# A change to a kernel

A Trainium2 kernel in Tile. Each change is traced through the code before it is run; then its result is given, and at the end why.

## The inputs

From the reference program:

~~~python
D_MODEL = 1024
BATCH = 1
SEQ = 512
DEPTH = 2
N_A_LAYERS = DEPTH // 2
N_B_LAYERS = DEPTH - N_A_LAYERS
HEAD_DIM = 64
MIX_WIDTH = D_MODEL
MEM_HEADS = 4
MEM_WIDTH = MEM_HEADS * HEAD_DIM
MAIN_WIDTH = MIX_WIDTH - MEM_WIDTH
CHUNK = 128
A_GROUPS = 6
A_GROUP_DIM = MAIN_WIDTH // A_GROUPS
FOX_HEADS = MAIN_WIDTH // HEAD_DIM
Q_BLOCK = 128
N_MEM = 256
D_FF = -(-8 * D_MODEL // (3 * 256)) * 256
RMS_EPS = 1e-6
LN_EPS = 1e-5
FORGET_BIAS = 4.0
kernel_name = "yoco_gmlp_fox_memory_hybrid"
_drawn_inputs = setup_inputs
def setup_inputs(seed: int = 0) -> dict:
    key = jax.random.key(seed)
    ks = jax.random.split(key, 24)
    f32 = jnp.float32
    def dense(k, shape, fan_in):
        return jax.random.normal(k, shape, f32) * (fan_in ** -0.5)
    def gain(k, shape):
        return 1.0 + 0.05 * jax.random.normal(k, shape, f32)
    x = jax.random.normal(ks[0], (BATCH, SEQ, D_MODEL), f32)
    mem = jax.random.normal(ks[1], (BATCH, N_MEM, D_MODEL), f32)
    w_shared_kv = jnp.concatenate([
        dense(ks[19], (D_MODEL, 2 * MAIN_WIDTH), D_MODEL),
        0.1 * dense(ks[20], (D_MODEL, FOX_HEADS), D_MODEL)], axis=-1)
    return {
        'x': x,
        'mem': mem,
        'ln_mix_pre': gain(ks[2], (DEPTH, D_MODEL)),
        'ln_mix_post': gain(ks[3], (DEPTH, D_MODEL)),
        'ln_ffn_pre': gain(ks[4], (DEPTH, D_MODEL)),
        'ln_ffn_post': gain(ks[5], (DEPTH, D_MODEL)),
        'ln_mem': gain(ks[6], (DEPTH, D_MODEL)),
        'w_mem_kv': dense(ks[7], (DEPTH, D_MODEL, 2 * MEM_WIDTH), D_MODEL),
        'w_out': dense(ks[8], (DEPTH, MIX_WIDTH, D_MODEL), MIX_WIDTH),
        'w_ffn_gate': dense(ks[9], (DEPTH, D_MODEL, D_FF), D_MODEL),
        'w_ffn_up': dense(ks[10], (DEPTH, D_MODEL, D_FF), D_MODEL),
        'w_ffn_down': dense(ks[11], (DEPTH, D_FF, D_MODEL), D_FF),
        'w_in_a': dense(ks[12], (N_A_LAYERS, D_MODEL, 2 * MAIN_WIDTH + MEM_WIDTH), D_MODEL),
        'w_spatial': dense(ks[13], (N_A_LAYERS, A_GROUPS, CHUNK, CHUNK), CHUNK),
        'b_spatial': 1.0 + 0.05 * jax.random.normal(ks[14], (N_A_LAYERS, A_GROUPS, CHUNK), f32),
        'ln_v_g': gain(ks[15], (N_A_LAYERS, MAIN_WIDTH)),
        'ln_v_b': 0.02 * jax.random.normal(ks[16], (N_A_LAYERS, MAIN_WIDTH), f32),
        'ln_shared': gain(ks[17], (D_MODEL,)),
        'w_shared_kv': w_shared_kv,
        'b_forget': FORGET_BIAS + 0.1 * jax.random.normal(ks[18], (FOX_HEADS,), f32),
        'w_in_b': dense(ks[21], (N_B_LAYERS, D_MODEL, MAIN_WIDTH + MEM_WIDTH), D_MODEL),
    }
def setup_inputs(seed=0):
    import zlib
    import numpy as np
    out = dict(_drawn_inputs(seed))
    spreads = {}
    factors = {'ln_mem': 5.18,
     'ln_v_b': 5.969,
     'b_forget': 28.472,
     'b_spatial': 2.788,
     'ln_v_g': 4.021,
     'ln_shared': 8.0}
    for name, (base, spread) in spreads.items():
        noise = np.random.default_rng([zlib.crc32(name.encode()), seed]).standard_normal(out[name].shape)
        drawn = base * np.exp(spread * noise) if base else spread * noise
        out[name] = jnp.asarray(drawn.astype(out[name].dtype))
    for name, factor in factors.items():
        out[name] = (out[name] * factor).astype(out[name].dtype)
    return out
~~~

## The kernel

This version passes the check below.

~~~python
from contextlib import ExitStack
import concourse.bass as bass
import concourse.tile as tile
from concourse import mybir
from concourse._compat import with_exitstack
F32 = mybir.dt.float32
F32R = mybir.dt.float32r
AF = mybir.ActivationFunctionType
ALU = mybir.AluOpType
AX = mybir.AxisListType
PSUM = bass.MemoryType.PSUM
P = 128
T = 512
D = 1024
KT = 8
TB = T // P
NMEM = 256
MAIN = 768
NG = 6
HID = 22
HEADS = 12
MH = 4
RMS_EPS = 1e-6
LN_EPS = 1e-5
NEG = -1.0e30
G_MIX_PRE, G_MIX_POST, G_FFN_PRE, G_FFN_POST, G_MEM, G_SHARED = 0, 2, 4, 6, 8, 10
HALVES = ((0, 256), (256, 512))
FULL = (0, 512)
ORDER = (6, 7, 0, 1, 2, 3, 4, 5)
@with_exitstack
def hybrid(ctx: ExitStack, tc: tile.TileContext, i: dict, out: bass.AP):
    nc = tc.nc
    cp = ctx.enter_context(tc.tile_pool(name="const", bufs=1))
    ap = ctx.enter_context(tc.tile_pool(name="acts", bufs=32))
    yp = ctx.enter_context(tc.tile_pool(name="plain", bufs=12))
    tp = ctx.enter_context(tc.tile_pool(name="temps", bufs=4))
    wp = ctx.enter_context(tc.tile_pool(name="weights", bufs=4))
    sp = ctx.enter_context(tc.tile_pool(name="small", bufs=8))
    pp = ctx.enter_context(tc.tile_pool(name="psum", bufs=3, space=PSUM))
    n_of = {}
    last_load = [None]
    def name(s):
        n_of[s] = n_of.get(s, 0) + 1
        return f"{s}_{n_of[s]}"
    def act(s, dt=F32R, shape=(P, T)):
        return ap.tile(list(shape), dt, tag="a", name=name(s))
    def plain(s, shape=(P, T), dt=F32):
        return yp.tile(list(shape), dt, tag="y", name=name(s))
    def prob(s, shape=(P, T)):
        return tp.tile(list(shape), F32, tag="p", name=name(s), bufs=6)
    def temp(s, shape=(P, T), tag="t", bufs=4, dt=F32):
        return tp.tile(list(shape), dt, tag=tag, name=name(s), bufs=bufs)
    def small(s, n=4, dt=F32):
        return sp.tile([P, n], dt, tag=f"s{n}", name=name(s))
    def ps(tag, shape=(P, T), s="ps"):
        return pp.tile(list(shape), F32, tag=tag, name=name(s), bufs=2 if tag == "tr" else 3)
    V, A, PE, G = nc.vector, nc.scalar, nc.tensor, nc.gpsimd
    gains = cp.tile([P, 11 * 8 + 8], F32, name="gains")
    nc.scalar.dma_start(gains, i["gains"])
    def gain(block, k):
        c = block * KT + k
        return gains[:, c : c + 1]
    ident = cp.tile([P, P], F32, name="ident")
    tmp = temp("ones")
    V.memset(tmp, 1.0)
    G.affine_select(out=ident, in_=tmp[:, :P], pattern=[[1, P]], compare_op=ALU.is_equal,
                    fill=0.0, base=0, channel_multiplier=-1)
    tri = cp.tile([P, T], F32R, name="tri")
    G.affine_select(out=tri, in_=tmp, pattern=[[1, T]], compare_op=ALU.is_ge,
                    fill=0.0, base=0, channel_multiplier=-1)
    ident_r = cp.tile([P, P], F32R, name="ident_r")
    V.tensor_copy(ident_r, ident)
    neg_f = temp("neg_f")
    V.memset(neg_f, 0.0)
    G.affine_select(out=neg_f[:, :P], in_=neg_f[:, :P], pattern=[[-1, P]], compare_op=ALU.is_ge,
                    fill=NEG, base=0, channel_multiplier=1)
    neg = cp.tile([P, P], F32R, name="neg")
    V.tensor_copy(neg, neg_f[:, :P])
    avg = cp.tile([P, 1], F32, name="avg")
    V.memset(avg, 1.0 / D)
    mhalf = cp.tile([P, 4], F32, name="mhalf")
    V.memset(mhalf, -0.5)
    def prepared(src, shape, eng=None):
        kt, w = shape
        n = kt * w
        raw = wp.tile([P, 1024], F32, tag="raw", name=name("raw"), bufs=2)
        dst = raw[:, :n].rearrange("p (a b) -> p a b", a=src.shape[1]) if len(src.shape) == 3 else raw[:, :n]
        last_load[0] = nc.sync.dma_start(dst, src)
        return weight_parts(raw, shape, eng)
    def weight_parts(raw, shape, eng=None):
        kt, w = shape
        n = kt * w
        hi = wp.tile([P, 1024], F32R, tag="hi", name=name("whi"))
        lo = wp.tile([P, 1024], F32R, tag="lo", name=name("wlo"))
        A.copy(hi[:, :n], raw[:, :n])
        (eng or V).tensor_sub(lo[:, :n], raw[:, :n], hi[:, :n])
        return [(hi[:, d : d + w], lo[:, d : d + w]) for d in range(0, n, w)]
    def mm3(o, w, x, start, stop):
        PE.matmul(o, w[0], x[0], start=start, stop=False)
        PE.matmul(o, w[0], x[1], start=False, stop=False)
        PE.matmul(o, w[1], x[0], start=False, stop=stop)
    def group(ws, xs, cols, tags, nk=KT, order=None, what="ps"):
        c0, c1 = cols
        outs = [ps(t, (P, c1 - c0), s=what) for t in tags]
        order = order or range(nk)
        for n, k in enumerate(order):
            for w, o in zip(ws, outs):
                mm3(o, w[k], (xs[k][0][:, c0:c1], xs[k][1][:, c0:c1]), n == 0, n == nk - 1)
        return outs
    def later(src_dst):
        with tc.issue_after(last_load[0].ins):
            for dst, src in src_dst:
                nc.sync.dma_start(dst, src)
    def split(src, hi, lo):
        A.copy(hi, src)
        V.tensor_sub(lo, src, hi)
    def scaled_parts(src, g, hi, lo):
        A.activation(hi, src, AF.Copy, scale=g)
        V.scalar_tensor_tensor(out=lo, in0=src, scalar=g, in1=hi, op0=ALU.mult, op1=ALU.subtract)
    def mean_cols(acc, tbs, st):
        for tb in tbs:
            PE.matmul(st[:, tb : tb + 1], acc[:, tb * P : (tb + 1) * P], avg, start=True, stop=True)
    def broadcast(r4, tbs, o, c0):
        for tb in tbs:
            PE.matmul(o[:, tb * P - c0 : (tb + 1) * P - c0], r4[:, tb : tb + 1].to_broadcast([P, P]),
                      ident, start=True, stop=True)
    def rsqrt(dst, src, n):
        G.tensor_tensor(out=dst, in0=src, in1=mhalf[:, :n], op=ALU.pow)
    class Norm:
        def __init__(self, s, width=T):
            self.acc = tp.tile([P, width], F32, tag="acc", name=name(f"acc_{s}"), bufs=2)
            self.r4 = small("r4")
            self.seen = {}
        def add(self, src, cols, eng=None):
            c0, c1 = cols
            if cols not in self.seen:
                self.seen[cols] = True
                A.activation(self.acc[:, c0:c1], src, AF.Square)
            else:
                sq = temp("sq", (P, 256), "sq", 3)
                A.activation(sq[:, : c1 - c0], src, AF.Square)
                (eng or G).tensor_add(self.acc[:, c0:c1], self.acc[:, c0:c1], sq[:, : c1 - c0])
        def finish(self, cols, extra=None):
            c0, c1 = cols
            tbs = range(c0 // P, c1 // P)
            t0, t1 = c0 // P, c1 // P
            st = ps("tr", (P, 4), s="st")
            mean_cols(self.acc, tbs, st)
            v = small("var")
            if extra is not None:
                e2 = small("e2")
                V.tensor_mul(e2[:, t0:t1], extra[:, t0:t1], extra[:, t0:t1])
                V.tensor_mul(v[:, t0:t1], st[:, t0:t1], e2[:, t0:t1])
                V.tensor_scalar_add(v[:, t0:t1], v[:, t0:t1], RMS_EPS)
            else:
                V.tensor_scalar_add(v[:, t0:t1], st[:, t0:t1], RMS_EPS)
            rsqrt(self.r4[:, t0:t1], v[:, t0:t1], t1 - t0)
            if extra is not None:
                V.tensor_mul(self.r4[:, t0:t1], self.r4[:, t0:t1], extra[:, t0:t1])
        def spread(self, cols, dst=None):
            c0, c1 = cols
            rb = ps("tr", (P, c1 - c0), s="rb")
            broadcast(self.r4, range(c0 // P, c1 // P), rb, c0)
            if dst is None:
                return rb
            V.tensor_copy(dst[:, c0:c1], rb)
    h = cp.tile([P, KT, T], F32, name="h")
    rbc = cp.tile([P, T], F32, name="rbc")
    def normed_parts(block, k, cols, hi, lo):
        c0, c1 = cols
        scaled_parts(h[:, k, c0:c1], gain(block, k), hi[:, c0:c1], lo[:, c0:c1])
    def parts(s):
        return [(act(f"{s}hi"), act(f"{s}lo")) for _ in range(KT)]
    mem_kv = []
    rmem = cp.tile([P, NMEM], F32, name="rmem")
    r4m = cp.tile([P, 2], F32, name="r4m")
    def load_mem():
        tiles = [plain("mem", (P, 2, NMEM)) for _ in range(KT // 2)]
        later([(t, i["mem"][:, 2 * k2 : 2 * k2 + 2, :]) for k2, t in enumerate(tiles)])
        return [tiles[k // 2][:, k % 2, :] for k in range(KT)]
    def mem_stats(memt):
        nm = Norm("mem", NMEM)
        for k in range(KT):
            nm.add(memt[k], (0, NMEM))
        nm.finish((0, NMEM))
        nm.spread((0, NMEM), rmem)
        V.tensor_copy(r4m, nm.r4[:, :2])
    def mem_project(layer, memt):
        xs = []
        for k in range(KT):
            t = act("mparts", shape=(P, 2, NMEM))
            scaled_parts(memt[k], gain(G_MEM + layer, k), t[:, 0, :], t[:, 1, :])
            xs.append((t[:, 0, :], t[:, 1, :]))
        keys = []
        for m in range(2):
            w = prepared(i["w_mem_k"][layer, m], (KT, P))
            [o] = group([w], xs, (0, NMEM), ["mm"])
            kf = temp("memk", (P, NMEM))
            V.tensor_mul(kf, o, rmem)
            hi = cp.tile([P, NMEM], F32R, tag=f"memk_hi{m}", name=f"memk_hi{layer}{m}")
            lo = cp.tile([P, NMEM], F32R, tag=f"memk_lo{m}", name=f"memk_lo{layer}{m}")
            split(kf, hi, lo)
            keys.append((hi, lo))
        vals = []
        ws = [prepared(i["w_mem_v"][layer, kh], (4, 256)) for kh in range(2)]
        for mt in range(2):
            o = ps("mm", (P, 256), s="memv")
            for k in range(KT):
                w = ws[k // 4][k % 4]
                mm3(o, (xs[k][0][:, mt * P : (mt + 1) * P], xs[k][1][:, mt * P : (mt + 1) * P]),
                    w, k == 0, k == KT - 1)
            vf = temp("memv", (P, 256))
            V.tensor_scalar_mul(vf, o, r4m[:, mt : mt + 1])
            hi = cp.tile([P, 2, 192], F32R, tag=f"memv_hi{mt}", name=f"memv_hi{layer}{mt}")
            lo = cp.tile([P, 2, 192], F32R, tag=f"memv_lo{mt}", name=f"memv_lo{layer}{mt}")
            value_parts(vf.rearrange("p (a b) -> p a b", a=2), hi, lo)
            vals.append((hi, lo))
        return keys, vals
    def value_parts(src, hi, lo):
        G.memset(hi[:, :, 64:128].bitcast(F32), 0.0)
        G.memset(lo[:, :, 64:128].bitcast(F32), 0.0)
        for j in range(2):
            s = src[:, :, j * 64 : (j + 1) * 64]
            a, b = hi[:, :, j * 128 : j * 128 + 64], lo[:, :, j * 128 : j * 128 + 64]
            A.copy(a, s)
            V.tensor_sub(b, s, a)
    def store(src, mixed, m):
        mixed[m] = act("mixedhi"), act("mixedlo")
        split(src, *mixed[m])
    class Softmax:
        def __init__(self):
            self.nmx, self.sm = small("nmx"), small("sm")
            self.p, self.tr = {}, {}
        def weigh(self, tb, lg, p):
            c = slice(tb, tb + 1)
            V.reduce_max(out=self.nmx[:, c], in_=lg, axis=AX.X, negate=True)
            A.activation(p, lg, AF.Exp, bias=self.nmx[:, c], accum_out=self.sm[:, c])
            self.p[tb] = p
        def norm(self, tb):
            c, p = slice(tb, tb + 1), self.p[tb]
            V.reciprocal(self.sm[:, c], self.sm[:, c])
            V.tensor_scalar_mul(p, p, self.sm[:, c])
        def turn(self, n, pieces):
            tr = ps("tr", s="tr")
            hi, lo = temp("pT", dt=F32R), temp("pT", dt=F32R)
            for at, src in enumerate(pieces):
                PE.transpose(tr[:, at * P : (at + 1) * P], src, ident)
            w = len(pieces) * P
            split(tr[:, :w], hi[:, :w], lo[:, :w])
            self.tr[n] = hi, lo
    class MemHead(Softmax):
        def __init__(self, layer, pr, j, q, shared, dst):
            super().__init__()
            self.kv, self.pr, self.j, self.q, self.shared, self.dst = mem_kv[layer], pr, j, q[pr], shared, dst
            self.blocks = (0, 1)
        def logits(self, tb):
            if tb % 2:
                self.two = prob("mp", (P, 2, NMEM))
            lg = ps("lg", (P, NMEM), s="mlg")
            r, c = slice(64 * self.j, 64 * self.j + 64), slice(tb * P, (tb + 1) * P)
            q, k = self.q, self.kv[0][self.pr]
            mm3(lg, (q[0][r, c], q[1][r, c]), (k[0][r, :], k[1][r, :]), True, True)
            self.weigh(tb, lg, self.two[:, tb % 2, :])
        def transpose(self, b):
            self.turn(b, [self.p[tb][:, b * P : (b + 1) * P] for tb in range(TB)])
        def values(self, b):
            if self.j == 0 and b == 0:
                self.shared.append(ps("lg", s="mo"))
            v = self.kv[1][b]
            c = slice(64 * self.j, 64 * self.j + 128)
            mm3(self.shared[0], (v[0][:, self.pr, c], v[1][:, self.pr, c]), self.tr[b],
                (self.j, b) == (0, 0), (self.j, b) == (1, 1))
            if (self.j, b) == (1, 1):
                store(self.shared[0], self.dst, 6 + self.pr)
    class FoxHead(Softmax):
        TURNS = ((0,), (1, 3), (2,))
        def __init__(self, pr, j, shared, pad, cL, cR, dst):
            super().__init__()
            self.pr, self.j, self.shared, self.pad, self.cL, self.cR, self.dst = pr, j, shared, pad, cL, cR, dst
            self.blocks = (0, 1, 2)
        def logits(self, tb):
            q, kk = self.shared["qk"]
            n_h = 2 * self.pr + self.j
            r = slice(64 * self.j, 64 * self.j + 64)
            p0, t3 = 32 * (n_h % 4), n_h // 4
            n = (tb + 1) * P
            c = slice(tb * P, n)
            lg = ps("mm" if tb == 0 else "lg", s="lg")
            PE.matmul(lg[:, :n], q[0][r, c], kk[0][r, :n], start=True, stop=False)
            PE.matmul(lg[:, :n], q[0][r, c], kk[1][r, :n], start=False, stop=False)
            PE.matmul(lg[:, :n], q[1][r, c], kk[0][r, :n], start=False, stop=False)
            PE.matmul(lg[:, :n], self.cL[t3][p0 : p0 + 12, c], self.cR[p0 : p0 + 12, :n], start=False,
                      stop=False, tile_position=(p0, 0))
            PE.matmul(lg[:, c], ident_r, neg, start=False, stop=True)
            if tb:
                self.room = prob("p")
            if tb == 2:
                self.beside = self.room
            at = 384 if tb == 0 else 0
            self.weigh(tb, lg[:, :n], (self.beside if tb == 0 else self.room)[:, at : at + n])
        def transpose(self, b):
            self.turn(b, [self.p[tb][:, sb * P : (sb + 1) * P] for sb in self.TURNS[b] for tb in range(sb, TB)])
        def values(self, b):
            if self.j == 0 and b == 0:
                self.shared["o"] = ps("mm", s="o")
            o, at = self.shared["o"], 0
            c = slice(64 * self.j, 64 * self.j + 128)
            for sb in self.TURNS[b]:
                n = T - sb * P
                x = tuple(t[:, at : at + n] for t in self.tr[b])
                mm3(o[:, sb * P :], (self.pad[0][:, sb, c], self.pad[1][:, sb, c]), x,
                    (self.j, sb) == (0, 0), (self.j, sb) == (1, 2))
                at += n
            if (self.j, b) == (1, 2):
                store(o, self.dst, self.pr)
    def attend(heads, before={}):
        prev = None
        for n, u in enumerate(list(heads) + [None]):
            if n in before:
                before[n]()
            r = prev
            for what in ("T0", "S3", "T1", "S2", "N3", "S1", "N2", "V0", "S0", "N1", "T2", "V1", "N0", "V2"):
                x = int(what[1])
                if what[0] in "SN":
                    if u:
                        (u.logits if what[0] == "S" else u.norm)(x)
                elif r and x in r.blocks:
                    (r.transpose if what[0] == "T" else r.values)(x)
            prev = u
    def mem_heads(layer, q, mixed):
        heads = []
        for pr in range(2):
            shared = []
            heads += [MemHead(layer, pr, j, q, shared, mixed) for j in range(2)]
        return heads
    def layer_a():
        a = parts("a")
        pre = Norm("x")
        wq = []
        for k in range(KT):
            nc.sync.dma_start(h[:, k, :], i["x"][:, k, :])
            normed_parts(G_MIX_PRE, k, FULL, *a[k])
            for c0, c1 in HALVES:
                pre.add(h[:, k, c0:c1], (c0, c1))
            if k in (1, 5):
                wq.append(prepared(i["w_a_q"][len(wq)], (KT, P)))
        for cols in HALVES:
            pre.finish(cols)
            pre.spread(cols, rbc)
        with tc.tile_pool(name="sgu", bufs=1) as lp:
            lng = lp.tile([P, MAIN], F32, name="lng")
            lnb = lp.tile([P, MAIN], F32, name="lnb")
            bsp = lp.tile([P, NG, P], F32, name="bsp")
            q = [scaled_queries(group([w], a, FULL, ["mm"])[0], rbc) for w in wq]
            memt = load_mem()
            mem_stats(memt)
            mem_kv.append(mem_project(0, memt))
            mixed = [None] * KT
            attend(mem_heads(0, q, mixed))
            vg = {}
            for j in range(3):
                ws = [prepared(i["w_a_v"][j, kh], (4, 256)) for kh in range(2)]
                for tp2 in range(2):
                    o = ps("mm", (P, 2, 256), s="v")
                    vt = plain("vg", (P, 2, 256))
                    for n in range(2):
                        c = slice((2 * tp2 + n) * P, (2 * tp2 + n + 1) * P)
                        for k in range(KT):
                            w = ws[k // 4][k % 4]
                            mm3(o[:, n, :], (a[k][0][:, c], a[k][1][:, c]), w, k == 0, k == KT - 1)
                        tk = 2 * tp2 + n
                        A.activation(vt[:, n, :], o[:, n, :], AF.Gelu_apprx_tanh,
                                     scale=pre.r4[:, tk : tk + 1])
                    vg[j, tp2] = vt
            later([(lng, i["ln_v_g"].partition_broadcast(P)), (lnb, i["ln_v_b"].partition_broadcast(P)),
                   (bsp.rearrange("p a b -> p (a b)"), i["b_sp"].partition_broadcast(P))])
            us = []
            for m in range(NG):
                w = prepared(i["w_a_u"][m], (KT, P))
                [o] = group([w], a, FULL, ["mm"])
                us.append(plain("u"))
                V.tensor_mul(us[m], o, rbc)
                A.activation(us[m], us[m], AF.Gelu_apprx_tanh)
            wsf = wp.tile([P, 1024], F32, tag="raw", name="wsf", bufs=2)
            later([(wsf[:, :MAIN].rearrange("p (a b) -> p a b", a=NG), i["w_sp"])])
            G.affine_select(out=wsf[:, :MAIN].rearrange("p (a b) -> p a b", a=NG),
                            in_=wsf[:, :MAIN].rearrange("p (a b) -> p a b", a=NG), pattern=[[0, NG], [1, P]],
                            compare_op=ALU.is_ge, fill=0.0, base=0, channel_multiplier=-1)
            ws = weight_parts(wsf, (NG, P))
            mv = lp.tile([P, TB, 2], F32, name="mv")
            for tk in range(TB):
                st = sp.tile([P, 3, 6], F32, tag="bn", name=name("bn"))
                for j in range(3):
                    V.bn_stats(out=st[:, j, :], in_=vg[j, tk // 2][:, tk % 2, :])
                V.bn_aggr(out=mv[:, tk, :], in_=st)
            rv = small("rv")
            V.tensor_scalar_add(rv, mv[:, :, 1], LN_EPS)
            rsqrt(rv, rv, 4)
            vp = {}
            for j in range(3):
                c = slice(j * 256, (j + 1) * 256)
                for tp2 in range(2):
                    vt = vg[j, tp2]
                    for n in range(2):
                        tk = 2 * tp2 + n
                        V.tensor_scalar(out=vt[:, n, :], in0=vt[:, n, :], scalar1=mv[:, tk, 0:1],
                                        scalar2=rv[:, tk : tk + 1], op0=ALU.subtract, op1=ALU.mult)
                    V.tensor_mul(vt, vt, lng[:, c].unsqueeze(1).to_broadcast([P, 2, 256]))
                    V.tensor_add(vt, vt, lnb[:, c].unsqueeze(1).to_broadcast([P, 2, 256]))
                    hi, lo = act("vhi", shape=(P, 2, 256)), act("vlo", shape=(P, 2, 256))
                    split(vt, hi, lo)
                    vp[j, tp2] = (hi, lo)
            for g in range(NG):
                o = ps("mm", (P, TB, P), s="s")
                for tk in range(TB):
                    hi, lo = vp[g // 2, tk // 2]
                    c = slice((g % 2) * P, (g % 2 + 1) * P)
                    mm3(o[:, tk, :], (hi[:, tk % 2, c], lo[:, tk % 2, c]), ws[g],
                        True, True)
                t = temp("s", (P, TB, P))
                V.tensor_add(t, o, bsp[:, g, :].unsqueeze(1).to_broadcast([P, TB, P]))
                t2 = temp("sgu")
                V.tensor_mul(t2, t.rearrange("p a b -> p (a b)"), us[g])
                store(t2, mixed, g)
        return mixed
    def scaled_queries(o, r):
        f = temp("q")
        V.scalar_tensor_tensor(out=f, in0=o, scalar=0.125, in1=r, op0=ALU.mult, op1=ALU.mult)
        hi, lo = act("qhi"), act("qlo")
        split(f, hi, lo)
        return hi, lo
    def residual(ys, norm, cols, post, pre, xs, extra=None, last=False):
        c0, c1 = cols
        norm.finish(cols, extra)
        rb = norm.spread(cols)
        for k in range(KT):
            t = temp("upd", (P, 256), "upd", 3)
            V.scalar_tensor_tensor(out=t[:, : c1 - c0], in0=ys[k][:, c0:c1], scalar=gain(post, k), in1=rb,
                                   op0=ALU.mult, op1=ALU.mult)
            V.tensor_add(h[:, k, c0:c1], h[:, k, c0:c1], t[:, : c1 - c0])
            if last:
                nc.sync.dma_start(out[:, k, c0:c1], h[:, k, c0:c1])
            else:
                normed_parts(pre, k, cols, *xs[k])
    def next_norm(norm, cols, dst):
        c0, c1 = cols
        for k in range(KT):
            norm.add(h[:, k, c0:c1], cols)
        norm.finish(cols)
        norm.spread(cols, dst)
    def halves(xs, weights, nk, order, evac):
        ws = [weights(m) for m in range(4, KT)]
        for cols in HALVES:
            for m, w in enumerate(ws, 4):
                [o] = group([w], xs, cols, ["mm" if m % 2 else "lg"], nk, order)
                evac(m, o, cols)
    def mix_out(layer, mixed):
        norm = Norm(f"mix{layer}")
        ys = [plain("y") for _ in range(KT)]
        def evac(m, o, cols):
            c0, c1 = cols
            V.tensor_copy(ys[m][:, c0:c1], o)
            norm.add(o, cols, V)
        def weights(m):
            return prepared(i["w_out"][layer, m], (KT, P))
        for m in range(4):
            [o] = group([weights(m)], mixed, FULL, ["mm" if m % 2 else "lg"], order=ORDER)
            V.tensor_copy(ys[m], o)
            for c0, c1 in HALVES:
                norm.add(ys[m][:, c0:c1], (c0, c1))
        halves(mixed, weights, KT, ORDER, evac)
        return norm, ys
    def boundary(norm, ys, post, extra, pre, nnorm, dst, lead):
        xs = parts("xs")
        run = lead(xs)
        for cols in HALVES:
            residual(ys, norm, cols, post, pre, xs, extra)
            c0, c1 = cols
            for k in range(KT):
                nnorm.add(h[:, k, c0:c1], cols)
            nnorm.finish(cols)
            nnorm.spread(cols, dst)
            run(cols)
        return xs
    def feed_forward(layer, mix_norm, mix_ys, extra=None):
        nnorm = Norm(f"pre{layer}")
        norm = Norm(f"ffn{layer}")
        rb = rbc
        groups = ((0, 8), (8, 16), (16, 22))
        def hidden(gate, up, f, cols):
            c0, c1 = cols
            n = c1 - c0
            gr = temp("gr")
            V.tensor_mul(gr[:, :n], gate, rb[:, c0:c1])
            s = temp("silu")
            A.activation(s[:, :n], gr[:, :n], AF.Silu)
            ff = temp("f")
            V.tensor_mul(ff[:, :n], up, s[:, :n])
            split(ff[:, :n], f[0][:, c0:c1], f[1][:, c0:c1])
        def blocks(m, eng=None):
            return [prepared(i[n][layer, m], (KT, P), eng) for n in ("w_gate", "w_up")]
        fs = []
        def lead(xs):
            fs.extend((act("fhi"), act("flo")) for _ in range(2))
            ws = blocks(0) + blocks(1, G)
            def run(cols):
                outs = group(ws, xs, cols, ["mm", "lg"] * 2)
                for m in range(2):
                    hidden(outs[2 * m], outs[2 * m + 1], fs[m], cols)
            return run
        a = boundary(mix_norm, mix_ys, G_MIX_POST + layer, None, G_FFN_PRE + layer, nnorm, rb, lead)
        ys = [plain("y") for _ in range(KT)]
        for gi, (k0, k1) in enumerate(groups):
            for m in range(k0 + len(fs), k1):
                fs.append((act("fhi"), act("flo")))
                outs = [group([w], a, FULL, [t])[0] for w, t in zip(blocks(m), ("mm", "lg"))]
                hidden(*outs, fs[-1], FULL)
            nk = k1 - k0
            final = gi == len(groups) - 1
            if final and extra:
                extra()
            def down(m):
                return prepared(i["w_down"][layer, m][:, k0:k1, :], (nk, P))
            def evac(m, o, cols):
                y = ys[m][:, cols[0] : cols[1]]
                if gi == 0:
                    A.copy(y, o)
                else:
                    V.tensor_add(y, o, y)
            for m in range(4 if final else KT):
                [o] = group([down(m)], fs, FULL, ["mm" if m % 2 else "lg"], nk)
                evac(m, o, FULL)
                if final:
                    for c0, c1 in HALVES:
                        norm.add(ys[m][:, c0:c1], (c0, c1))
            def last_evac(m, o, cols):
                evac(m, o, cols)
                norm.add(ys[m][:, cols[0] : cols[1]], cols, V)
            if final:
                halves(fs, down, nk, None, last_evac)
            fs = []
        return norm, ys, nnorm.r4
    def layer_b(norm, ys, extra, fp):
        bnorm = Norm("b")
        r4b = bnorm.r4
        qm = [(act("qhi"), act("qlo")) for _ in range(2)]
        qs = [plain("q") for _ in range(6)]
        def queries(m, o, cols):
            c0, c1 = cols
            f = qs[m] if m < 6 else temp("q")
            V.scalar_tensor_tensor(out=f[:, c0:c1], in0=o, scalar=0.125, in1=rbc[:, c0:c1],
                                   op0=ALU.mult, op1=ALU.mult)
            if m >= 6:
                split(f[:, c0:c1], qm[m - 6][0][:, c0:c1], qm[m - 6][1][:, c0:c1])
        def lead(xs):
            first = (6, 7, 0, 1)
            ws = [prepared(i["w_b_q"][m], (KT, P), G if m < 6 else None) for m in first]
            def run(cols):
                for m, o in zip(first, group(ws, xs, cols, ["mm", "lg"] * 2)):
                    queries(m, o, cols)
            return run
        a = boundary(norm, ys, G_FFN_POST, extra, G_MIX_PRE + 1, bnorm, rbc, lead)
        for m in range(2, 6):
            [o] = group([prepared(i["w_b_q"][m], (KT, P))], a, FULL, ["mm" if m % 2 else "lg"])
            queries(m, o, FULL)
        mixed = [None] * KT
        padded = [[fp.tile([P, TB, 192], F32R, name=f"pad{n}{x}") for x in range(2)] for n in range(2)]
        for t in padded[0] + padded[1]:
            G.memset(t[:, :, 64:128].bitcast(F32), 0.0)
        s_act = parts("s")
        for k in range(KT):
            normed_parts(G_SHARED, k, FULL, *s_act[k])
        attend(mem_heads(1, qm, mixed))
        wf = wp.tile([P, KT, HEADS], F32, tag="wf", name="wf", bufs=1)
        wfh = wp.tile([P, KT, HEADS], F32R, tag="wfh", name="wfh", bufs=1)
        wfl = wp.tile([P, KT, HEADS], F32R, tag="wfl", name="wfl", bufs=1)
        later([(wf, i["w_f"])])
        split(wf, wfh, wfl)
        o = ps("mm", s="f")
        for k in range(KT):
            mm3(o[:HEADS, :], (wfh[:, k, :], wfl[:, k, :]), s_act[k], k == 0, k == KT - 1)
        zr = plain("zr")
        V.tensor_copy(zr[:HEADS, :], o[:HEADS, :])
        zt = ps("tr", (P, TB, HEADS), s="zt")
        for tb in range(TB):
            PE.transpose(zt[:, tb, :], zr[:HEADS, tb * P : (tb + 1) * P], ident[:HEADS, :HEADS])
        bf = cp.tile([P, HEADS], F32, name="bf")
        later([(bf, i["b_f"].partition_broadcast(P))])
        def fsmall(s, dt=F32):
            return sp.tile([P, TB, HEADS], dt, tag="fs", name=name(s), bufs=10)
        z = fsmall("z")
        for tb in range(TB):
            V.scalar_tensor_tensor(out=z[:, tb, :], in0=zt[:, tb, :], scalar=r4b[:, tb : tb + 1], in1=bf,
                                   op0=ALU.mult, op1=ALU.add)
        az, e, w1, l1, c1_ = fsmall("az"), fsmall("e"), fsmall("w1"), fsmall("l1"), fsmall("c1")
        A.activation(az, z, AF.Abs)
        A.activation(e, az, AF.Exp, scale=-1.0)
        V.tensor_scalar_add(w1, e, 1.0)
        A.activation(l1, w1, AF.Ln)
        V.scalar_tensor_tensor(out=c1_, in0=w1, scalar=-1.0, in1=e, op0=ALU.add, op1=ALU.subtract)
        V.reciprocal(w1, w1)
        V.tensor_mul(c1_, c1_, w1)
        V.tensor_sub(l1, l1, c1_)
        lf = fsmall("lf")
        V.scalar_tensor_tensor(out=lf, in0=z, scalar=0.0, in1=l1, op0=ALU.min, op1=ALU.subtract)
        lfh, lfl = fsmall("lfh", F32R), fsmall("lfl", F32R)
        split(lf, lfh, lfl)
        cs = ps("mm", s="cs")
        for tb in range(TB):
            n = T - tb * P
            for part in (lfh, lfl):
                PE.matmul(cs[:HEADS, tb * P :], part[:, tb, :], tri[:, :n],
                          start=(tb == 0 and part is lfh), stop=(tb == TB - 1 and part is lfl))
        ch, cl, nh, nl = (plain(s, dt=F32R) for s in ("ch", "cl", "nh", "nl"))
        A.copy(ch[:HEADS, :], cs[:HEADS, :])
        V.tensor_sub(cl[:HEADS, :], cs[:HEADS, :], ch[:HEADS, :])
        A.activation(nh[:HEADS, :], cs[:HEADS, :], AF.Copy, scale=-1.0)
        V.scalar_tensor_tensor(out=nl[:HEADS, :], in0=cs[:HEADS, :], scalar=-1.0, in1=nh[:HEADS, :],
                               op0=ALU.mult, op1=ALU.subtract)
        cL, cR, one = [act("cL") for _ in range(3)], act("cR"), act("one")
        V.memset(cR.bitcast(F32), 1.0)
        V.memset(one.bitcast(F32), 1.0)
        for t3 in range(3):
            G.memset(cL[t3].bitcast(F32), 0.0)
            own = slice(4 * t3, 4 * t3 + 4)
            for row, src in enumerate((one, one, ch, cl)):
                nc.sync.dma_start(cL[t3][4 * t3 + row :: 32, :].bitcast(F32), src[own, :].bitcast(F32))
            for row, src in enumerate((nh, nl)):
                nc.sync.dma_start(cR[4 * t3 + row :: 32, :].bitcast(F32), src[own, :].bitcast(F32))
        keys, vals = [], {}
        for m in range(6):
            keys.append(act("k", F32))
            [o] = group([prepared(i["w_k"][m], (KT, P))], s_act, FULL, ["mm"])
            V.tensor_mul(keys[m], o, rbc)
        for j in range(3):
            ws = [prepared(i["w_v"][j, kh], (4, 256)) for kh in range(2)]
            for t2 in range(2):
                vf = plain("vf", (P, 2, 256))
                for n in range(2):
                    tk = 2 * t2 + n
                    o = ps("mm", (P, 256), s="v")
                    c = slice(tk * P, (tk + 1) * P)
                    for k in range(KT):
                        mm3(o, (s_act[k][0][:, c], s_act[k][1][:, c]), ws[k // 4][k % 4], k == 0, k == KT - 1)
                    V.tensor_scalar_mul(vf[:, n, :], o, r4b[:, tk : tk + 1])
                vals[j, t2] = vf
        heads, before = [], {}
        for pr in range(6):
            shared, pad = {}, padded[pr % 2]
            before[max(len(heads) - 1, 0)] = lambda pr=pr, shared=shared, pad=pad: pair_parts(pr, shared, pad)
            heads += [FoxHead(pr, j, shared, pad, cL, cR, mixed) for j in range(2)]
        def pair_parts(pr, shared, pad):
            q, kk = [(act("hi"), act("lo")) for _ in range(2)]
            split(qs[pr], *q)
            split(keys[pr], *kk)
            for t2 in range(2):
                src = vals[pr // 2, t2][:, :, (pr % 2) * P : (pr % 2 + 1) * P]
                for x in range(2):
                    a, b = (t[:, 2 * t2 : 2 * t2 + 2, 128 * x : 128 * x + 64] for t in pad)
                    A.copy(a, src[:, :, 64 * x : 64 * x + 64])
                    G.tensor_sub(b, src[:, :, 64 * x : 64 * x + 64], a)
            shared["qk"] = q, kk
        attend(heads, before)
        return mixed
    mixed = layer_a()
    norm, ys = mix_out(0, mixed)
    norm, ys, extra = feed_forward(0, norm, ys, lambda: mem_kv.append(mem_project(1, load_mem())))
    with tc.tile_pool(name="fox", bufs=1) as fp:
        mixed = layer_b(norm, ys, extra, fp)
    norm, ys = mix_out(1, mixed)
    norm, ys, extra = feed_forward(1, norm, ys)
    for cols in HALVES:
        residual(ys, norm, cols, G_FFN_POST + 1, None, None, extra, last=True)
def _blocks(w):
    k, m = w.shape
    return w.reshape(k // P, P, m // P, P).transpose(2, 1, 0, 3)
def _moving(w):
    m = w.shape[1]
    return w.reshape(2, 4, P, m // 256, 256).transpose(3, 0, 2, 1, 4)
def kernel(**inputs):
    import numpy as np
    import concourse.bacc as bacc
    from concourse.bass_utils import run_bass_kernel_spmd
    x = {k: np.asarray(v) for k, v in inputs.items()}
    col = lambda v: v.reshape(KT, P).T
    tokens = lambda v: v[0].T.reshape(KT, P, -1).transpose(1, 0, 2)
    gains = [col(x[n][l]) for n in ("ln_mix_pre", "ln_mix_post", "ln_ffn_pre", "ln_ffn_post", "ln_mem")
             for l in range(2)] + [col(x["ln_shared"]), np.zeros((P, 8), np.float32)]
    in_a, skv, in_b = x["w_in_a"][0], x["w_shared_kv"], x["w_in_b"][0]
    flat = lambda w: w.reshape(*w.shape[:-2], -1)
    stack = lambda f, w: np.stack([f(w[l]) for l in range(2)])
    arrays = {
        "x": tokens(x["x"]),
        "mem": tokens(x["mem"]),
        "gains": np.concatenate(gains, axis=1),
        "w_a_u": flat(_blocks(in_a[:, :MAIN])),
        "w_a_v": flat(_moving(in_a[:, MAIN : 2 * MAIN])),
        "w_a_q": flat(_blocks(in_a[:, 2 * MAIN :])),
        "w_mem_k": stack(lambda w: flat(_blocks(w[:, :256])), x["w_mem_kv"]),
        "w_mem_v": stack(lambda w: flat(_moving(w[:, 256:])[0]), x["w_mem_kv"]),
        "w_out": stack(lambda w: flat(_blocks(w)), x["w_out"]),
        "w_gate": stack(lambda w: flat(_blocks(w)), x["w_ffn_gate"]),
        "w_up": stack(lambda w: flat(_blocks(w)), x["w_ffn_up"]),
        "w_down": stack(_blocks, x["w_ffn_down"]),
        "w_k": flat(_blocks(skv[:, :MAIN])),
        "w_v": flat(_moving(skv[:, MAIN : 2 * MAIN])),
        "w_f": skv[:, 2 * MAIN :].reshape(KT, P, HEADS).transpose(1, 0, 2),
        "w_b_q": flat(_blocks(in_b)),
        "w_sp": x["w_spatial"][0].transpose(2, 0, 1),
        "b_sp": x["b_spatial"][0].reshape(-1),
        "ln_v_g": x["ln_v_g"][0],
        "ln_v_b": x["ln_v_b"][0],
        "b_f": x["b_forget"],
    }
    arrays = {f"in_{n}": np.ascontiguousarray(a) for n, a in arrays.items()}
    nc = bacc.Bacc("TRN2", target_bir_lowering=False, num_devices=1)
    aps = {n[3:]: nc.dram_tensor(n, a.shape, mybir.dt.from_np(a.dtype), kind="ExternalInput").ap()
           for n, a in arrays.items()}
    out = nc.dram_tensor("out", (P, KT, T), F32, kind="ExternalOutput").ap()
    with tile.TileContext(nc) as tc:
        hybrid(tc, aps, out)
    r = run_bass_kernel_spmd(nc, [arrays], core_ids=[0])
    got = r.results[0]["out"]
    return np.ascontiguousarray(got.transpose(1, 0, 2).reshape(D, T).T[None])
~~~

## The check

Each version is built for the chip and then run in the instruction-level simulator with its race detector on. The run must end, and the outputs must be finite and agree with the reference within bounds. A version can fail by a data race, a semaphore race, a deadlock, NaN or inf, wrong values, a read of memory that it has not written, or a refusal by the build. The simulator fills memory that was never written with NaN and refuses most reads of bytes that still belong to an earlier tile. Tile gives a tile its slot at its first write; tiles of one tag take their slots in the order in which the code first writes them, while other ready work may be reordered; a deadlock over slots is found when the kernel is built. The race detector takes semaphore waits and drains, with what follows from them, as order. Queue order serves between TensorE's matmuls and transposes, except in the row-tile case below; on another engine it does not order a compute instruction's write after an earlier compute instruction's read, whatever the distance. It also counts as data races, when nothing orders them, two engines on one PSUM bank and 32-partition quadrant, reads included; two matmuls from different row tiles of one tiling mode into one bank and quadrant; and two Pool instructions in which different Q7 cores both read or both write the same 16 partitions, the cores being counted from each operand's start partition. A wait on an engine's compute instruction covers its earlier compute instructions. Most reads of SBUF or PSUM bytes last written under another tensor's name are refused, padding included.

## Change 1, to the kernel above

~~~diff
--- before.py
+++ after.py
@@ -285,7 +285,7 @@
             p0, t3 = 32 * (n_h % 4), n_h // 4
             n = (tb + 1) * P
             c = slice(tb * P, n)
-            lg = ps("mm" if tb == 0 else "lg", s="lg")
+            lg = ps("lg", s="lg")
             PE.matmul(lg[:, :n], q[0][r, c], kk[0][r, :n], start=True, stop=False)
             PE.matmul(lg[:, :n], q[0][r, c], kk[1][r, :n], start=False, stop=False)
             PE.matmul(lg[:, :n], q[1][r, c], kk[0][r, :n], start=False, stop=False)
@@ -313,20 +313,25 @@
                 at += n
             if (self.j, b) == (1, 2):
                 store(o, self.dst, self.pr)
-    def attend(heads, before={}):
-        prev = None
+    def attend(heads, before={}, between={}):
+        r = None
         for n, u in enumerate(list(heads) + [None]):
             if n in before:
                 before[n]()
-            r = prev
-            for what in ("T0", "S3", "T1", "S2", "N3", "S1", "N2", "V0", "S0", "N1", "T2", "V1", "N0", "V2"):
+            more = list(between.get(n, ()))
+            for what in ("T0", "S3", "T1", "S2", "N3", "F0", "S1", "N2", "V0", "S0", "N1", "T2", "V1", "N0", "F1", "V2"):
                 x = int(what[1])
-                if what[0] in "SN":
+                if what[0] == "F":
+                    if more:
+                        more.pop(0)()
+                elif what[0] in "SN":
                     if u:
                         (u.logits if what[0] == "S" else u.norm)(x)
                 elif r and x in r.blocks:
                     (r.transpose if what[0] == "T" else r.values)(x)
-            prev = u
+            for f in more:
+                f()
+            r = u
     def mem_heads(layer, q, mixed):
         heads = []
         for pr in range(2):
@@ -570,7 +575,21 @@
         s_act = parts("s")
         for k in range(KT):
             normed_parts(G_SHARED, k, FULL, *s_act[k])
-        attend(mem_heads(1, qm, mixed))
+        keys, vals, wv = [], {}, {}
+        def key_block(m):
+            keys.append(act("k", F32))
+            [o] = group([prepared(i["w_k"][m], (KT, P))], s_act, FULL, ["mm"])
+            V.tensor_mul(keys[m], o, rbc)
+        def value_block(j, tk):
+            if tk == 0:
+                wv[j] = [prepared(i["w_v"][j, kh], (4, 256)) for kh in range(2)]
+            if tk % 2 == 0:
+                vals[j, tk // 2] = plain("vf", (P, 2, 256))
+            o = ps("mm", (P, 256), s="v")
+            c = slice(tk * P, (tk + 1) * P)
+            for k in range(KT):
+                mm3(o, (s_act[k][0][:, c], s_act[k][1][:, c]), wv[j][k // 4][k % 4], k == 0, k == KT - 1)
+            V.tensor_scalar_mul(vals[j, tk // 2][:, tk % 2, :], o, r4b[:, tk : tk + 1])
         wf = wp.tile([P, KT, HEADS], F32, tag="wf", name="wf", bufs=1)
         wfh = wp.tile([P, KT, HEADS], F32R, tag="wfh", name="wfh", bufs=1)
         wfl = wp.tile([P, KT, HEADS], F32R, tag="wfl", name="wfl", bufs=1)
@@ -627,23 +646,10 @@
                 nc.sync.dma_start(cL[t3][4 * t3 + row :: 32, :].bitcast(F32), src[own, :].bitcast(F32))
             for row, src in enumerate((nh, nl)):
                 nc.sync.dma_start(cR[4 * t3 + row :: 32, :].bitcast(F32), src[own, :].bitcast(F32))
-        keys, vals = [], {}
-        for m in range(6):
-            keys.append(act("k", F32))
-            [o] = group([prepared(i["w_k"][m], (KT, P))], s_act, FULL, ["mm"])
-            V.tensor_mul(keys[m], o, rbc)
-        for j in range(3):
-            ws = [prepared(i["w_v"][j, kh], (4, 256)) for kh in range(2)]
-            for t2 in range(2):
-                vf = plain("vf", (P, 2, 256))
-                for n in range(2):
-                    tk = 2 * t2 + n
-                    o = ps("mm", (P, 256), s="v")
-                    c = slice(tk * P, (tk + 1) * P)
-                    for k in range(KT):
-                        mm3(o, (s_act[k][0][:, c], s_act[k][1][:, c]), ws[k // 4][k % 4], k == 0, k == KT - 1)
-                    V.tensor_scalar_mul(vf[:, n, :], o, r4b[:, tk : tk + 1])
-                vals[j, t2] = vf
+        key_block(0)
+        attend(mem_heads(1, qm, mixed), between={n: [lambda m=n + 1: key_block(m)] for n in range(5)})
+        for tk in range(TB):
+            value_block(0, tk)
         heads, before = [], {}
         for pr in range(6):
             shared, pad = {}, padded[pr % 2]
@@ -660,7 +666,8 @@
                     A.copy(a, src[:, :, 64 * x : 64 * x + 64])
                     G.tensor_sub(b, src[:, :, 64 * x : 64 * x + 64], a)
             shared["qk"] = q, kk
-        attend(heads, before)
+        pieces = [(j, tk) for j in (1, 2) for tk in range(TB)]
+        attend(heads, before, {n: [lambda x=x: value_block(*x) for x in pieces[2 * n : 2 * n + 2]] for n in range(4)})
         return mixed
     mixed = layer_a()
     norm, ys = mix_out(0, mixed)
~~~

### Trace

1. Hunks in order.
 - `FoxHead.logits`: the `tb == 0` logits tile moves from PSUM tag `mm` to `lg`, which has 3 slots.
 - `attend`: gains `between`, slots `F0` (after `N3`) and `F1` (after `N0`), and a flush of leftovers; `prev` is folded into `r`.
 - `layer_b`, before `wf`: the memory attend is removed there. `key_block` and `value_block` are defined, with `keys`, `vals`, `wv`. Tags touched: `a`, `y`, `raw`/`hi`/`lo`, `mm`.
 - After the `cL`/`cR` DMAs: the key and value loops go. `key_block(0)`, the memory attend with keys 1 to 5 between, then `value_block(0, 0..3)` come in.
 - Fox attend: `pieces` of j = 1 and 2 run two per trip for n = 0..3.

2. PSUM tag move. Banks are `mm` 3, `lg` 3, `tr` 2, so 8 in all, unchanged. A Fox head takes four `lg` tiles, each released after `reduce_max` and the `Exp` of its own block. Neither needs a later `lg` tile. Three slots suffice for that chain. This hunk closes.

3. `attend` control flow. Does `r` still name the previous head? `r = None` at the start and `r = u` at the end of the trip, so inside trip n it is head n-1, as `prev` was. `before[n]()` runs ahead of it. `more` is a fresh list, so `pop(0)` does not eat the argument. The lambdas bind `m=n + 1` and `x=x`, so no late binding. Memory heads: 4 plus `None` gives n = 0..4, keys 1..5. Keys are appended in order 0..5. Fox pieces: n=0 (1,0),(1,1); n=1 (1,2),(1,3); n=2 (2,0),(2,1); n=3 (2,2),(2,3). All 12 value blocks exist.

4. Are values written before being read? `pair_parts(pr)` reads `vals[pr // 2, t2]`. The `before` keys are `max(len(heads)-1, 0)`: 0, 1, 3, 5, 7, 9 for pr 0..5. pr 2 (j=1) at n=3 follows trips 0 and 1, which finish j=1; pr 4 (j=2) at n=7 follows trip 3. The padding columns of `pad` are set by `G.memset` earlier. The data dependencies hold.

5. Tag `y`, 12 slots. `qs` 6, then `zr`, `ch`, `cl`, `nh`, `nl` make 11; those five die with the transposes and DMAs. The six `vf` tiles then give 12. Enough.

6. Tag `a`, 32 slots, during the memory attend. Is there room with `qm` alive longer?
 - Before it: `qm` 4, `s_act` 16, `cL` 3, `cR` 1, `one` 1, which is 25.
 - `key_block(0)`: 26. n=0: key 1, 27. n=1: key 2, 28; the logits of heads 0 and 1 end there, so `qm[0]` frees 2.
 - n=2: key 3, then `mixed[6]` (2 tiles): 29 with `one` still counted.
 - n=3: key 4, 30. n=4: `qm[1]` is free, key 5 and `mixed[7]`: 31, or 30 once `one` is released after its DMAs.
 It fits with no wait.

7. The same tag at the start of the Fox attend. Which act tiles are alive at `before[0]`, that is `pair_parts(0)`?
 - `s_act` 16: read by every `value_block`, through `s_act[k][0][:, c]` and `s_act[k][1][:, c]` for all k. The last reader is now `value_block(2, 3)`, in trip n=3. In the old code all value blocks stood before `attend(heads, before)`.
 - `cL` 3 and `cR` 1: read by the Fox heads, `cR` by all 12 and each `cL` by four.
 - `keys` 6: `keys[m]` is last read by `pair_parts(m)`.
 - `mixed[6]`, `mixed[7]`: 4, read in `mix_out(1, ...)`.
 Sum 16 + 4 + 6 + 4 = 30. Two slots are free.

8. `pair_parts(0)` asks for four: `q, kk = [(act("hi"), act("lo")) for _ in range(2)]`. A slot is taken at first write, and the writes are `split(qs[pr], *q)` then `split(keys[pr], *kk)`.
 - q hi takes slot 31, q lo slot 32.
 - kk hi, `A.copy(hi, src)` on `keys[0]`, needs a 33rd slot.
 What may release one? `keys[0]` is released only after `V.tensor_sub(lo, src, hi)`, which itself needs kk hi. q hi and q lo are released after the logits of Fox heads 0 and 1, which read `kk[0]`. `cL`, `cR` and `mixed` live longer still; `keys[1..5]` need later `pair_parts`, whose tiles of tag `a` come behind kk hi. Only `s_act` remains, and it needs all value blocks done.

9. Can the scheduler run the remaining value blocks ahead while kk hi waits? Other ready work may be reordered, so the question is whether a tag's order forbids it. The `mm` order in the Fox attend:
 - n=0: v(1,0) at `F0`, v(1,1) at `F1`; there is no previous head.
 - n=1: v(1,2) at `F0`; then `V0` of head 0 (`j == 0 and b == 0`) does `self.shared["o"] = ps("mm", s="o")`; then v(1,3) at `F1`.
 - n=2: v(2,0), v(2,1). n=3: v(2,2), then `o` of pair 1 at `V0`, then v(2,3).
 Tiles of one tag are first written in code order, so v(1,3) cannot take its `mm` slot until pair 0's `o` is first written.
 That write is `mm3(o[:, sb * P :], ...)` with `self.tr[0]`: the transposed probabilities of head 0, from its logits, from `kk`.

10. The cycle: kk hi waits for a tile of `s_act`; `s_act` waits for v(2,3), and already for v(1,3); v(1,3) waits in `mm` order behind pair 0's `o`; `o` waits for the softmax of head 0; that waits for kk hi. No instruction outside the cycle frees a slot of `a`. Reordering v(1,0) to v(1,2) ahead helps nothing, since each `s_act` tile has readers in every block.

11. Does any miscount loosen it? Two extra free slots would be needed. `one` and `qm` are already counted as free in step 7, and so are the `a` tiles of the boundary. All six keys are first written before pair 0's q in tag order, and the four `mixed` tiles too. The 30 is a floor.

12. Remaining places. The weight tiles `hi`/`lo` have 4 slots: `wv[1]` holds 2 from n=0 to n=1 and `wv[2]` 2 from n=2 to n=3, so that tag is not the limit. The PSUM accesses of `value_block` are those of the removed loop, on tiles that Tile orders. Values and dtypes are unchanged.

13. Weighing: no data, numeric or operand fault appears. The slot cycle of steps 7 to 10 is independent of schedule and is met when the kernel is built. The forecast is a deadlock over the 32 `a` slots, at kk hi of the first Fox pair.

Verdict before the run: it deadlocks (chance of passing: 4 in 100).

### Result

The version deadlocked.

~~~text
DeadlockException: Deadlock detected!
Tile hi_2_6171 (needed by I-6175, InstTensorCopy from kernel.py::115) is waiting for a slot of tag 'a' of pool 'acts' (bufs=32); all of that tag's slots are held by cL_1_5551, cL_2_5552, cL_3_5553, cR_1_5554, hi_1_6169, k_1_5579, k_2_5635, k_3_5720, k_4_5812, k_5_5907, k_6_5984, lo_1_6170, mixedhi_10_6023, mixedhi_9_5868, mixedlo_10_6024, mixedlo_9_5869, shi_1_5438, shi_2_5440, shi_3_5442, shi_4_5444, shi_5_5446, shi_6_5448, shi_7_5450, shi_8_5452, slo_1_5439, slo_2_5441, slo_3_5443, slo_4_5445, slo_5_5447, slo_6_5449, slo_7_5451, slo_8_5453.
Tile raw_121_7574 (needed by I-7575, InstDMACopy from kernel.py::88) is waiting for a slot of tag 'raw' of pool 'weights' (bufs=2); all of that tag's slots are held by raw_119_7502, raw_120_7536.
Tile whi_120_7504 (needed by I-7506, InstTensorCopy from kernel.py::95) is waiting for a slot of tag 'hi' of pool 'weights' (bufs=4); all of that tag's slots are held by whi_116_6207, whi_117_6213, whi_118_6483, whi_119_6489.
If the tiles on a line above must be live at the same time, raise bufs= for their tag or give some of them another tag.
  line 727, in kernel: with tile.TileContext(nc) as tc:
~~~

## Trying a fix

Steps 7 to 10 found it: the 32 named holders of tag `a` are step 7's 30 plus `hi_1_6169` and `lo_1_6170`; `hi_2_6171`, pair 0's `kk` hi, waits. Each `kk` needs slots outside `a`; tag `y` has them, and interleaving stays.

~~~diff
--- before.py
+++ after.py
@@ -657,5 +657,6 @@
             heads += [FoxHead(pr, j, shared, pad, cL, cR, mixed) for j in range(2)]
         def pair_parts(pr, shared, pad):
-            q, kk = [(act("hi"), act("lo")) for _ in range(2)]
+            q = act("hi"), act("lo")
+            kk = plain("hi", dt=F32R), plain("lo", dt=F32R)
             split(qs[pr], *q)
             split(keys[pr], *kk)
~~~

Tag `a` peaks at 32: 30 plus pair 0's `q`; later 24 fixed, four keys, `q` of pair 1 and `mixed[0]`, before `s_act` must end. Tag `y` starts at 8 and peaks at 12: at n=1, and at n=3 with four `qs`, four `vf` and two `kk` pairs. Shape and slot size match, so SBUF does not grow. Both counts are exact fits, so a missed holder or a hidden race is the risk; a pass is likely. Chance of passing: 88 in 100.

The patched version passed the check.

The run confirms that the build ends and the outputs hold with `kk` in tag `y`; the patched version was not run on a chip. It cures the fault and keeps every interleaved block. It gives up all spare `y` slots at the counted peaks, which the run did not print. The forecast's count for tag `a` leaves out one moment: in code order pair 1 asks for its `q` while pair 0's `q` still stands, which is 24 fixed, five keys and four `q` tiles, or 33. So the last of these tiles has to wait for a release; the logits of head 1 release pair 0's `q`, and those logits need nothing of pair 1, so this wait closes no circle. "Each `kk` needs slots outside `a`" is too wide: from pair 2 on, `s_act` can drain first, so moving only pairs 0 and 1 is another place.

## Why change 1 failed

The rule that decides is the stated one: a tile gets its slot at its first write, and tiles of one tag are first written in code order. A holder must therefore be releasable without the tile that waits. Before the change all value blocks stood ahead of `attend(heads, before)`, so `s_act` could drain before the first Fox pair finished taking its tiles.

On a chip. The build stops while the instructions are being ordered, so no program exists and nothing reaches a chip.

The trace in hindsight. Step 7 decided it, with its floor for tag `a`, and step 8 set the four tiles of `pair_parts(0)` against the two free slots. The message confirms both. The `mm` link of steps 9 and 10 rests on the stated rule of first-write order, and the message does not name it. The patched version bears out that room for pair 0's two `kk` tiles outside `a` opens the circle. Pair 1 has to be counted as well: with `kk` in `a` it would ask for a 33rd slot while `s_act` still stands, so moving pair 0 alone would likely not have been enough.

To carry over. When matmul blocks are moved into a later loop, recount the slots of every tag whose tiles they keep alive, through each trip until the last moved block and not only up to the first new tile, and check whether the PSUM tag's first-write order places the freeing blocks behind that loop's own results.
